# Split-precision row-sum matmul for the spatial gate, and a re-timed schedule of weight sums, roots and attention/output steps on Pool, ScalarE and VectorE

A Trainium2 kernel in raw Bass, reviewed for correctness before it was run.

## The reference

~~~python
import math
import jax, jax.numpy as jnp
from jax import lax
import numpy as np
D_MODEL = 1024
BATCH = 1
SEQ = 1024
DEPTH = 1
CHUNK = 64
D_MIX = D_MODEL
D_A = D_MIX // 2
H_A = 4
C_A = D_A // H_A
MIX_BLOCK = 128
D_B = D_MIX - D_A
HEAD_DIM = 64
H_B = D_B // HEAD_DIM
KV_B = 2
GQA = H_B // KV_B
WINDOW = 128
WIN_CHUNKS = WINDOW // CHUNK
N_BUCKETS = 32
MAX_DISTANCE = 128
IN_WIDTH = 2 * D_A + D_B + 2 * KV_B * HEAD_DIM
D_FF = -(-8 * D_MODEL // (3 * 256)) * 256
EPS = 1e-6
NEG = -1e30
kernel_name = "hybrid_sgu_swa_sink_t5_trunk"
def rms_norm(x, g):
    xf = x.astype(jnp.float32)
    y = xf * lax.rsqrt(jnp.mean(xf * xf, axis=-1, keepdims=True) + EPS)
    return (y * g.astype(jnp.float32)).astype(x.dtype)
def layer_norm(x, g, b):
    xf = x.astype(jnp.float32)
    mu = jnp.mean(xf, axis=-1, keepdims=True)
    var = jnp.mean(jnp.square(xf - mu), axis=-1, keepdims=True)
    y = (xf - mu) * lax.rsqrt(var + EPS)
    return (y * g.astype(jnp.float32) + b.astype(jnp.float32)).astype(x.dtype)
def t5_bucket(rel):
    nb = N_BUCKETS // 2
    bucket = (rel > 0).astype(jnp.int32) * nb
    n = jnp.abs(rel)
    max_exact = nb // 2
    large = max_exact + (jnp.log(jnp.maximum(n, 1).astype(jnp.float32) / max_exact)
                         / math.log(MAX_DISTANCE / max_exact) * (nb - max_exact)).astype(jnp.int32)
    large = jnp.minimum(large, nb - 1)
    return bucket + jnp.where(n < max_exact, n, large)
def spatial_gating(u, v, ln_g, ln_b, w_s, b_s):
    B, S, _ = v.shape
    u = jax.nn.gelu(u)
    v = layer_norm(jax.nn.gelu(v), ln_g, ln_b)
    vb = v.reshape(B, S // MIX_BLOCK, MIX_BLOCK, H_A, C_A)
    chunk_id = jnp.arange(MIX_BLOCK) // CHUNK
    mask = chunk_id[:, None] >= chunk_id[None, :]
    w = jnp.where(mask[None], w_s, jnp.zeros_like(w_s))
    mixed = jnp.einsum('hpq,bnqhc->bnphc', w, vb) + b_s.T[None, None, :, :, None]
    return u * mixed.reshape(B, S, D_A)
def window_sink_attention(q, k, v, sinks, rel_bias):
    B, S = q.shape[:2]
    NC = S // CHUNK
    W = WIN_CHUNKS * CHUNK
    qc = q.reshape(B, NC, CHUNK, KV_B, GQA, HEAD_DIM)
    def band(t):
        tc = t.reshape(B, NC, CHUNK, KV_B, HEAD_DIM)
        tp = jnp.pad(tc, ((0, 0), (WIN_CHUNKS - 1, 0), (0, 0), (0, 0), (0, 0)))
        return jnp.concatenate([tp[:, s:s + NC] for s in range(WIN_CHUNKS)], axis=2)
    kb, vb = band(k), band(v)
    logits = jnp.einsum('bnqkgd,bnjkd->bnkgqj', qc, kb,
                        preferred_element_type=jnp.float32) * (HEAD_DIM ** -0.5)
    qpos = jnp.arange(CHUNK)[:, None]
    jpos = jnp.arange(W)[None, :]
    rel = jpos - (WIN_CHUNKS - 1) * CHUNK - qpos
    bias = rel_bias[t5_bucket(rel)].astype(jnp.float32)
    bias = bias.transpose(2, 0, 1).reshape(KV_B, GQA, CHUNK, W)
    key_abs = jnp.arange(NC)[:, None] * CHUNK + jpos - (WIN_CHUNKS - 1) * CHUNK
    valid = key_abs >= 0
    logits = jnp.where(valid[None, :, None, None, None, :], logits + bias, NEG)
    sink = sinks.astype(jnp.float32).reshape(1, 1, KV_B, GQA, 1, 1)
    m = jnp.maximum(jnp.max(logits, axis=-1, keepdims=True), sink)
    p = jnp.exp(logits - m)
    denom = jnp.sum(p, axis=-1, keepdims=True) + jnp.exp(sink - m)
    out = jnp.einsum('bnkgqj,bnjkd->bnqkgd', (p / denom).astype(v.dtype), vb)
    return out.reshape(B, S, H_B * HEAD_DIM)
def setup_inputs(seed: int = 0) -> dict:
    key = jax.random.key(seed)
    ks = jax.random.split(key, 18)
    f32 = jnp.float32
    nrm = lambda k, shape, s: jax.random.normal(k, shape, f32) * s
    return {
        "x": nrm(ks[0], (BATCH, SEQ, D_MODEL), 1.0),
        "mix_norm_g": 1.0 + nrm(ks[1], (DEPTH, D_MODEL), 0.05),
        "w_in": nrm(ks[2], (DEPTH, D_MODEL, IN_WIDTH), D_MODEL ** -0.5),
        "sgu_ln_g": 1.0 + nrm(ks[3], (DEPTH, D_A), 0.05),
        "sgu_ln_b": nrm(ks[4], (DEPTH, D_A), 0.02),
        "sgu_w": nrm(ks[5], (DEPTH, H_A, MIX_BLOCK, MIX_BLOCK), MIX_BLOCK ** -0.5),
        "sgu_b": 1.0 + nrm(ks[6], (DEPTH, H_A, MIX_BLOCK), 0.1),
        "sinks": nrm(ks[7], (DEPTH, H_B), 0.5),
        "rel_bias": nrm(ks[8], (N_BUCKETS, H_B), 0.5),
        "group_norm_g": 1.0 + nrm(ks[9], (DEPTH, D_MIX), 0.05),
        "w_out": nrm(ks[10], (DEPTH, D_MIX, D_MODEL), D_MIX ** -0.5),
        "ffn_norm_g": 1.0 + nrm(ks[11], (DEPTH, D_MODEL), 0.05),
        "w_gate": nrm(ks[12], (DEPTH, D_MODEL, D_FF), D_MODEL ** -0.5),
        "w_up": nrm(ks[13], (DEPTH, D_MODEL, D_FF), D_MODEL ** -0.5),
        "w_down": nrm(ks[14], (DEPTH, D_FF, D_MODEL), D_FF ** -0.5),
        "final_norm_g": 1.0 + nrm(ks[15], (D_MODEL,), 0.05),
    }
def reference(x, mix_norm_g, w_in, sgu_ln_g, sgu_ln_b, sgu_w, sgu_b, sinks, rel_bias,
              group_norm_g, w_out, ffn_norm_g, w_gate, w_up, w_down, final_norm_g):
    B, S, _ = x.shape
    splits = [D_A, 2 * D_A, 2 * D_A + D_B, 2 * D_A + D_B + KV_B * HEAD_DIM]
    for l in range(DEPTH):
        h = rms_norm(x, mix_norm_g[l])
        proj = h @ w_in[l]
        u_a, v_a, q, k, v = jnp.split(proj, splits, axis=-1)
        y_a = spatial_gating(u_a, v_a, sgu_ln_g[l], sgu_ln_b[l], sgu_w[l], sgu_b[l])
        y_b = window_sink_attention(q.reshape(B, S, H_B, HEAD_DIM),
                                    k.reshape(B, S, KV_B, HEAD_DIM),
                                    v.reshape(B, S, KV_B, HEAD_DIM),
                                    sinks[l], rel_bias)
        y_a = rms_norm(y_a, group_norm_g[l, :D_A])
        y_b = rms_norm(y_b, group_norm_g[l, D_A:])
        x = x + jnp.concatenate([y_a, y_b], axis=-1) @ w_out[l]
        h = rms_norm(x, ffn_norm_g[l])
        x = x + (jax.nn.silu(h @ w_gate[l]) * (h @ w_up[l])) @ w_down[l]
    return rms_norm(x, final_norm_g)
_drawn_inputs = setup_inputs
def setup_inputs(seed=0):
    import zlib
    import numpy as np
    out = dict(_drawn_inputs(seed))
    spreads = {}
    factors = {'sgu_ln_g': 11.454, 'sgu_ln_b': 27.865, 'sinks': 46.696, 'sgu_b': 3.105}
    for name, (base, spread) in spreads.items():
        noise = np.random.default_rng([zlib.crc32(name.encode()), seed]).standard_normal(out[name].shape)
        drawn = base * np.exp(spread * noise) if base else spread * noise
        out[name] = __import__('jax').numpy.asarray(drawn.astype(out[name].dtype))
    for name, factor in factors.items():
        out[name] = (out[name] * factor).astype(out[name].dtype)
    return out
~~~

## The kernel before

This version passed the check below.

Parts that the change does not touch are left out, as marked.

~~~python
import concourse.bass as bass
from concourse import mybir
from contextlib import ExitStack
def bucket_runs(chunk, window, n_buckets, max_distance):
    nb = n_buckets // 2
    exact = nb // 2
    assert max_distance == exact * 2 ** ((nb - exact) // 2)
    def bucket(rel):
        n = abs(rel)
        far = n if n < exact else min(exact + (n * n // (exact * exact)).bit_length() - 1, nb - 1)
        return (nb if rel > 0 else 0) + far
    runs = []
    for at, rel in enumerate(range(1 - window, chunk)):
        if runs and runs[-1][0] == bucket(rel):
            runs[-1][2] = at + 1
        else:
            runs.append([bucket(rel), at, at + 1])
    return runs
def hybrid_trunk_layer(nc, x, xT, mix_gT, w_in, sgu_ln_g, sgu_ln_b, sgu_w, sgu_b, sinks, rel_bias,
                       group_norm_g, w_out, ffn_norm_g, w_gate, w_up, w_down, final_norm_g, out):
    F32, F32R = mybir.dt.float32, mybir.dt.float32r
    ALU, ACT, AX = mybir.AluOpType, mybir.ActivationFunctionType, mybir.AxisListType
    P = 128
    ROWS, D = x.shape
    T = ROWS // P
    K = D // P
    DA = sgu_ln_g.shape[0]
    HA = sgu_w.shape[0]
    NBUCK, HB = rel_bias.shape
    DH = (D - DA) // HB
    KV = 2
    G = HB // KV
    CH = 64
    NCH = ROWS // CH
    WIN = 2 * CH
    KW = CH + P
    FT = w_gate.shape[1] // P
    IT = FT // 2
    HALF = ROWS // 2
    EPS, NEG = 1e-6, -1e30
    SCALE = DH ** -0.5
    C = 512
    HT = T // 2
    assert T == 8 and K == 8 and HA == 4 and G == 4 and D == 2 * C and DA == C
    BASE = -(-(nc.sbuf_usable_end - nc.sbuf_bytes_remaining) // 64) * 64
# ... lines 46 to 61 left out
    w_lo = [at(f"w_lo{s}", 132 + 8 * s, [P, K, P], F32R) for s in range(2)]
    wv_raw = [at(f"wv_raw{j}", 144 + 4 * j, [P, 2, C]) for j in range(4)]
    raw = [at(f"raw{s}", 160 + 4 * s, [P, D]) for s in range(2)]
    vn = at("vn", 144, [P, HA, T, P])
    bsB = at("bsB", 188, [P, HA, P])
    sgu_raw = at("sgu_raw", 190, [P, HA, P])
    roots = [at("roots0", 184, [P, C]), at("roots1", 186, [P, C])]
    kT, vT = at("kT", 192, [P, CH + ROWS]), at("vT", 196.25, [P, CH + ROWS])
    ident = at("ident", 200.5, [P, P])
    small = at("small", 201, [P, 256])
    sgu_wT, Bc = at("sgu_wT", 202, [P, HA, P]), at("Bc", 204, [P, HA, P])
    NV = K + 2 * HA
    vecs, ones = at("vecs", 206, [NV, P]), at("ones", 206.5, [P, P])
    PR = ("P1", "P2", "P6", "P5", "P7", "P3", "P4")
    D_AT = {"D2": (64, 72, 176), "D1": (80, 88, 88), "D3": (0, 16, 16), "D4": (32, 48, 48)}
    D_hi = {n: at(f"{n}_hi", a[0], [P, 4, C], F32R) for n, a in D_AT.items()}
    D_raw = {n: at(f"{n}_raw", a[1], [P, 4, C]) for n, a in D_AT.items()}
    D_lo = {n: at(f"{n}_lo", a[2], [P, 4, C], F32R) for n, a in D_AT.items()}
    xb = at("xb", 168, [P, 4, C])
    GP, U, V = at("GP", 168, [P, 4, C]), at("U", 40, [P, 4, C]), at("V", 56, [P, 4, C])
    W = [at("W0", 190, [P, C]), at("W1", 30, [P, C])]
    s1 = [at(f"s1_{i}", 112 + 2 * i, [P, 4, P]) for i in range(4)]
    s2 = [at(f"s2_{i}", 120 + 2 * i, [P, 4, P]) for i in range(4)]
    stg = [at(f"stg{i}", 160 + 2 * i, [P, 4, P]) for i in range(4)]
    stg_x = [at(f"stg_x{k}", 160 + 2 * k, [P, C]) for k in range(4)]
# ... lines 87 to 96 left out
    S = at("S", 16, [P, KV, 2, 2, WIN])
# ... lines 98 to 109 left out
    QT = HT
# ... lines 111 to 115 left out
    COMBO_RAW = {"T1": T14_raw[:, :, 0], "T4": T14_raw[:, :, 1], "T2": T23_raw[:, :, 0], "T3": T23_raw[:, :, 1], "B22": B22_raw[:]}
    COMBO_LO = {"T1": T14_lo[:, :, 0], "T4": T14_lo[:, :, 1], "T2": T23_lo[:, :, 0], "T3": T23_lo[:, :, 1], "B22": B22_lo[:]}
    COMBO_HI = {n: at(n + "_hi", a, [P, QT, 4, P], F32R)[:] for n, a in (("T2", 8), ("T1", 16), ("T3", 32), ("T4", 40), ("B22", 48))}
    COMBO_HI.update(B11=B11[:, :, 0], B21=B21[:, :, 0])
    COMBO_LO.update(B11=B11[:, :, 1], B21=B21[:, :, 1])
    LO_AT = {"P1": (168, 172), "P2": (176, 180), "P3": (184, 186), "P4": (88, 92), "P5": (72, 76), "P6": (64, 68), "P7": (80, 84)}
    HI_AT = {"P1": (170, 174), "P2": (178, 182), "P3": (202, 204), "P4": (90, 94), "P5": (74, 78), "P6": (66, 70), "P7": (82, 86)}
# ... lines 123 to 132 left out
    WQ = C // 2
    wd = at("wd", 162, [P, 4, WQ])
    SLOTS_AT = (128, 136, 144, 152, 64, 72, 80, 112, 120, 88, 96, 104)
    NSLOT = len(SLOTS_AT)
# ... lines 137 to 142 left out
    Y = at("Y", 32, [P, T, D])
# ... lines 144 to 163 left out
    bias_dram = nc.dram_tensor("bias_by_offset", [CH, HB, KW], F32, kind="Internal")
    x2_dram = nc.dram_tensor("x2_rows", [T, P, D], F32, kind="Internal")
    a_dram = {n: nc.dram_tensor(f"act_{n}", [IT, P, C], F32, kind="Internal") for n in ("A11", "A12", "A22", "S1", "S2", "S3", "S4")}
    wT_dram = nc.dram_tensor("w_down_T", [IT, 4, P, C], F32, kind="Internal")
# ... lines 168 to 175 left out
    COL = {"k": 2 * DA + HB * DH, "v": 2 * DA + HB * DH + KV * DH}
    ITEMS = ["k", "v"]
    UNITS = [(c, h) for c in ITEMS for h in range(2)]
    IN_A = {"P1": (0, 0), "P2": (0, 1), "P7": (1, 0), "P3": (0, 1), "P4": (1, 1)}
    IN_BANK_A, IN_BANK_B = (0, 1, 2, 7), (5, 6)
    IN_ORDER = {p: (2, 3, 0, 1) if p == "P4" else (0, 1, 2, 3) for p in PR}
    CORNER_ORDER = {p: (2, 3, 0, 1) if p in ("P2", "P4") else (0, 1, 2, 3) for p in PR}
    BLOCK = (32, 32, 16, 16)
    IN_SLOT = tuple(n * b for n in (4, 2, 3) for b in BLOCK)
    D_SCALED, D_SPLITS = {"D2": 0, "D1": 4, "D3": 8, "D4": 16}, ("D2", "D1", "D3", "D4")
    COPIED, ADDED, CORNERS = ("P1", "P6", "P5"), ("P2", "P5", "P7", "P3"), ("P2", "P7", "P3", "P4")
    CORNER = {"P2": (0, 1), "P7": (1, 0), "P3": (0, 0), "P4": (1, 1)}
    GATES = ((0, 1), (2, 1), (1, 0), (3, 0), (0, 0), (2, 0), (1, 1), (3, 1))
    GATE_U = (GP[:, 2], GP[:, 3], V[:, 2], V[:, 3], U[:, 2], U[:, 3], W[0][:], W[1][:])
    SQUARE_TO = (1, 0, 2, 3, 0, 3, 0, 3)
    YA_SUMS = ((1, 0, 2), (2, 3, 4), (2, 0, 5), (2, 3, 6), (1, 0, 7), (1, 3, 8))
    YA_ROWS = (2, 3, 4, 5, 0, 1, 6, 7)
    YA_TOTALS = ((V[:, 2], 4), (roots[1], 6))
    IN_PRODUCTS, W_SPLITS, W_SUMS, D_SPLIT, IN_COPIES, IN_ADDS = 32, 30, 16, 16, 12, 16
# ... lines 195 to 200 left out
    def added_at(p, i):
        return 4 * ADDED.index(p) + i + 1
    def corner_at(p, i):
        return 4 + 4 * CORNERS.index(p) + CORNER_ORDER[p].index(i) + 1
    def in_bank(p, i):
        return IN_BANK_A[i] if p in ("P1", "P6", "P7", "P4") else IN_BANK_B[i % 2]
    OPENS = ("P1", "P2", "P5")
    ROWS_OF = {"P1": "B11", "P2": "B21", "P3": "B22", "P4": "T4", "P5": "T1", "P6": "T2", "P7": "T3"}
    IDX = {(p, m): 2 * n + m for n, p in enumerate(PR) for m in range(2)}
    NP = 2 * len(PR)
    PREP = [[("P1", 0), ("P1", 1), ("P2", 0), ("P6", 0), ("P2", 1), ("P6", 1)] + [(p, m) for p in ("P5", "P4", "P7", "P3") for m in range(2)]]
    PREP += [[(p, m) for p in ("P1", "P2", "P6", "P4", "P5", "P7", "P3") for m in range(2)]] * (IT - 1)
    SUMS = [[(n, m) for n in order for m in range(2)] for order in [("S1", "S2", "S4", "S3")] + [("S1", "S2", "S3", "S4")] * (IT - 1)]
    WD_AT = [[0]] + [[2 * i - 1, 2 * i] for i in range(1, IT - 1)] + [[2 * IT - 3, 2 * IT - 2, 2 * IT - 1]]
    OUT = [(0, 0), (0, 1)] + [u for r in range(T - 1) for u in ((r + 1, 0), (r + 1, 1), (r, 2), (r, 3))] + [(T - 1, 2), (T - 1, 3)]
    def out_at(r, n):
        return OUT.index((r, n)) + 1
    H2_BANK = {(r, kh): 7 for r in range(T) for kh in range(2)}
    H2_BANK.update({(T - 2, 1): 2, (T - 1, 0): 0, (T - 1, 1): 1})
    COMBOS = ("T1", "T3", "B22", "T4")
    BANK_A = ((3, 4), (2, 7))
    BANK_B, BANK_C = (5, 6), (0, 1)
    DOWN_BANK = {"P1": (2, 7, 5, 6), "P2": (3, 4, 0, 1)}
    DOWN_BANK.update(P6=DOWN_BANK["P1"], P7=DOWN_BANK["P1"], P4=DOWN_BANK["P1"], P5=DOWN_BANK["P2"], P3=DOWN_BANK["P2"])
    DOWN_A = {"P1": "A11", "P2": "A12", "P3": "S4", "P4": "A22", "P5": "S1", "P6": "S2", "P7": "S3"}
    DOWN_T = {"P5": 1, "P6": 3, "P7": 0, "P4": 2}
    DOWN_W = {"P1": (0, 0), "P2": (1, 0), "P3": (1, 1)}
    DOWN_Y = {"P1": (0, 0), "P2": (0, 0), "P6": (0, 1), "P5": (HT, 1), "P7": (HT, 1), "P3": (0, 1), "P4": (HT, 0)}
    STEPS = [(p, j) for p in PR for j in range(IT)]
    NSTEP = len(STEPS)
    AHEAD = 5
# ... lines 232 to 239 left out
    WARM = 15
    ROOT_BANK, MIX_BANK = (2, 7), (3, 4)
    STORES = [[slice(0, D)]] * (T - 1) + [[slice(0, C), slice(C, D)]]
    with ExitStack() as ctx:
        ps = ctx.enter_context(nc.psum_tensor("ps", [P, 8, C], F32))
        def sem(name):
            return ctx.enter_context(nc.semaphore(name))
# ... lines 247 to 256 left out
        LOADED = [16 if k == 0 else 32 for k in range(K)]
# ... lines 258 to 294 left out
        def _(sp):
# ... lines 296 to 315 left out
            for k in range(K):
                sp.dma_start(wv_raw[k // 2][:, k % 2, :], w_in_k[:, k, DA:2 * DA]).then_inc(block_in[k] if k else wv0_in, 16)
                xT_load(0, k)
            sp.dma_start(rel_rep[:].rearrange("p b h -> p (b h)"),
# ... lines 320 to 557 left out
        def _(pool):
            nc.gpsimd.memset(ident[:], 0.0).then_inc(ident_set, 1)
            nc.gpsimd.memset(minus_half, -0.5).then_inc(consts_ready, 1)
            pool.wait_ge(ident_set, 1)
            nc.gpsimd.affine_select(out=ident[:], in_=ident[:], compare_op=ALU.not_equal, fill=1.0, base=0,
                                    pattern=[[-1, P]], channel_multiplier=1).then_inc(ident_ready, 1)
            def root(src, ms, dst, n, mse, done, value):
                nc.gpsimd.tensor_scalar(ms, src, 1.0 / n, EPS, ALU.mult, ALU.add).then_inc(mse, 1)
                pool.wait_ge(mse, value)
                nc.gpsimd.tensor_tensor(dst, ms, minus_half[:, 0:dst.shape[1]], ALU.pow).then_inc(done, 1)
            def x_roots(h):
                cs = slice(HT * h, HT * h + HT)
                pool.wait_ge(x_sq, HT * h + HT)
                root(ssq_x[:, cs], ms_x[:, cs], rstd_x[:, cs], D, x_mse, x_rstd, h + 1)
            def v_root(r):
                pool.wait_ge(v_stats, r + 1)
                nc.gpsimd.tensor_scalar(ms_v[:, r:r + 1], mv_v[:, 2 * r + 1:2 * r + 2], EPS, None, ALU.add).then_inc(v_mse, 1)
                pool.wait_ge(v_mse, r + 1)
                nc.gpsimd.tensor_tensor(rstd_v[:, r:r + 1], ms_v[:, r:r + 1], minus_half[:, 0:1], ALU.pow).then_inc(v_rstd, 1)
            pool.wait_ge(consts_ready, 1)
            nc.gpsimd.memset(ones[:], 1.0).then_inc(zero_ready, 1)
            nc.gpsimd.memset(kT[:, 0:CH], 0.0).then_inc(zero_ready, 1)
            nc.gpsimd.memset(vT[:, 0:CH], 0.0).then_inc(zero_ready, 1)
            pool.wait_ge(rel_in, 16)
            runs = bucket_runs(CH, WIN, NBUCK, 128)
            for n, (b, lo, hi) in enumerate(runs):
                last = nc.gpsimd.tensor_copy(by_offset[:, :, lo:hi],
                                             rel_rep[:, b, :].unsqueeze(2).to_broadcast([CH, HB, hi - lo]))
                if n == len(runs) // 3:
                    x_roots(0)
                    for r in range(HT):
                        v_root(r)
            last.then_inc(rel_built, 1)
# ... lines 591 to 613 left out
            def gate(g):
                h, half = GATES[g]
                if g == 0:
                    pool.wait_ge(ya_mixed, 2 * HA)
                pool.wait_ge(u_ready, g + 1)
                slot = vn[:, h, HT * half:HT * half + HT].rearrange("p t n -> p (t n)")
# ... lines 620 to 646 left out
            rootA(0)
            def w_sum(i, n, m):
                sub = nc.gpsimd.tensor_tensor
                if n == "S1":
# ... lines 651 to 654 left out
                elif n == "S2":
# ... lines 656 to 658 left out
                    else:
                        pool.wait_ge(A12_in[m], 32)
                    pool.wait_ge(w_summed, summed_at(i, "S1", m))
                    sub(w_r["P6", m][:], w_r["P5", m][:], (w_r["P1", m] if i else A11x[m])[:], ALU.subtract).then_inc(w_summed, 1)
                elif n == "S3":
# ... lines 664 to 666 left out
                else:
                    pool.wait_ge(A12_in[m], 16 * (i + 2))
                    if i:
                        pool.wait_ge(prod_done, done_at(i - 1, "P3", m))
                    pool.wait_ge(w_summed, summed_at(i, "S2", m))
                    sub(w_r["P3", m][:], w_r["P2", m][:], w_r["P6", m][:], ALU.subtract).then_inc(w_summed, 1)
            def yb_sums(r):
                pool.wait_ge(yb_squared, r + 1)
                nc.gpsimd.tensor_tensor(yb_sq[:, 0:2], yb_sq[:, 0:2], yb_sq[:, 2:4], ALU.add).then_inc(yb_halved, 1)
                pool.wait_ge(yb_halved, r + 1)
                if r:
                    pool.wait_ge(yb_T, r)
                nc.gpsimd.tensor_tensor(yb_sum4[:], yb_sq[:, 0], yb_sq[:, 1], ALU.add).then_inc(yb_summed, 1)
            yb_sums(0)
            for r in range(T):
                if r == T - 1:
                    pool.wait_ge(out_done, out_at(T - 1, 1))
                    for n, m in SUMS[0][:2]:
                        w_sum(0, n, m)
                if r >= 1:
                    pool.wait_ge(x2_sq, r)
                    root(ssq2[:, r - 1:r], ms2[:, r - 1:r], rstd2[:, r - 1:r], D, ms2_ready, rstd2_ready, r)
                pool.wait_ge(yb_totalled, r + 1)
                root(ssqB[:, r:r + 1], msB[:, r:r + 1], rB[:, r:r + 1], DA, msB_ready, rB_ready, r + 1)
                if r + 2 < T:
                    yb_sums(r + 1)
                if r == 0:
                    rootA(1)
            for n, m in SUMS[0][2:5]:
                w_sum(0, n, m)
            def wd_sums(q):
                n = 4 * q
                pool.wait_ge(wd_in, 32 * (q + 1))
                for d, x, y in ((1, 1, 0), (3, 3, 1), (2, 2, 3), (0, 3, 0)):
                    nc.gpsimd.tensor_tensor(wd[:, d, :], wd[:, x, :], wd[:, y, :], ALU.subtract).then_inc(wd_summed, 1)
                    n += 1
                    pool.wait_ge(wd_summed, n)
            def a_sums(i):
                pool.wait_ge(a_ready, 4 * i + 3)
                if i:
                    pool.wait_ge(A12_S_out, 80 * i)
                nc.gpsimd.tensor_tensor(Q1[:], U2[:], U5[:], ALU.add).then_inc(a_summed, 1)
                if i:
                    pool.wait_ge(A12_S_out, 80 * i)
                pool.wait_ge(a_summed, 4 * i + 1)
                nc.gpsimd.tensor_tensor(Q2[:], Q1[:], U1[i % 2][:], ALU.subtract).then_inc(a_summed, 1)
                nc.gpsimd.tensor_tensor(U2[:], U1[i % 2][:], U2[:], ALU.subtract).then_inc(a_summed, 1)
                if i:
                    pool.wait_ge(A12_S_out, 80 * i)
                pool.wait_ge(a_ready, 4 * i + 4)
                pool.wait_ge(a_summed, 4 * i + 2)
                nc.gpsimd.tensor_tensor(Q4[:], U4[:], Q2[:], ALU.subtract).then_inc(a_summed, 1)
            pool.wait_ge(x2_sq, T)
            root(ssq2[:, T - 1:T], ms2[:, T - 1:T], rstd2[:, T - 1:T], D, ms2_ready, rstd2_ready, T)
# ... lines 721 to 739 left out
            pool.wait_ge(half_sq, HT)
            nc.gpsimd.tensor_scalar(ms_h, ssq_h, 1.0 / D, EPS, ALU.mult, ALU.add).then_inc(half_mse, 1)
            pool.wait_ge(half_mse, 1)
            for r in range(HT, T - 1):
                pool.wait_ge(ssq_ready, r + 1)
                nc.gpsimd.tensor_scalar(ms_f[:, r:r + 1], ssq_f[:, r:r + 1], 1.0 / D, ms_h[:, r - HT:r - HT + 1], ALU.mult, ALU.add).then_inc(fin_mse, 1)
                pool.wait_ge(fin_mse, r + 1)
                nc.gpsimd.tensor_tensor(rstd_f[:, r:r + 1], ms_f[:, r:r + 1], minus_half[:, 0:1], ALU.pow).then_inc(fin_rstd, 1)
            pool.wait_ge(fin_mse, T)
            nc.gpsimd.tensor_tensor(rstd_f[:, T - 1:T], ms_f[:, T - 1:T], minus_half[:, 0:1], ALU.pow).then_inc(fin_rstd, 1)
        @block.tensor
        def _(pe):
            mm = nc.tensor.matmul
            def split_mm(dst, lhs, rhs, start, stop, onto=False):
                mm(dst, lhs[0], rhs[0], start=start, stop=False, skip_group_check=onto)
                mm(dst, lhs[0], rhs[1], start=False, stop=False, skip_group_check=onto)
# ... lines 756 to 789 left out
            for k in range(2, K):
                gate_block(0, k)
                if k == 5:
                    pe.wait_ge(setup_in, 112)
                    for h in range(HA):
                        last = nc.tensor.transpose(ps[:, 5, h * P:(h + 1) * P], sgu_raw[:, h, :], ident[:])
                    last.then_inc(setup_T, 1)
                    nc.tensor.transpose(ps[:, 4, 0:NV], vecs[:], ident[0:NV, 0:NV]).then_inc(setup_T, 1)
            pe.wait_ge(gains_ready, 1)
            pe.wait_ge(wT_copied, 1)
            for k in range(K):
                gate_block(1, k)
                if k == 4:
                    pe.wait_ge(wT_ready, 1)
                    pe.wait_ge(zero_ready, 3)
                    pe.wait_ge(v_ready, HT)
                    mm(ps[:, 3, :], ones[:], sgu_wT[:].rearrange("q h p -> q (h p)"), start=True, stop=True).then_inc(rowsum_done, 1)
                    roots_T(0)
            def unit(j):
                c, half = UNITS[j]
                pe.wait_ge(w_split, ITEMS.index(c) + 1)
                if j >= 2:
                    pe.wait_ge(c_out, j - 1)
                s = ITEMS.index(c)
                for k in range(K):
                    last = split_mm(ps[:, j % 2, :], (w_hi[s][:, k], w_lo[s][:, k]), (hT_hi[half][:, k], hT_lo[half][:, k]), k == 0, k == K - 1)
                last.then_inc(prod_done, 1)
            IN_ROWS = {"P1": (hT_hi[1][:, 0:4], hT_lo[1][:, 0:4]), "P2": (hT_hi[1][:, 4:8], hT_lo[1][:, 4:8]), "P3": (hT_hi[0][:, 4:8], hT_lo[0][:, 4:8])}
            IN_ROWS.update({p: (D_hi[n][:], D_lo[n][:]) for p, n in (("P6", "D2"), ("P5", "D1"), ("P7", "D3"), ("P4", "D4"))})
# ... lines 819 to 876 left out
            def value_windows(w):
                if w < 2:
                    pe.wait_ge(ya_mixed, 2 * HA)
                else:
                    pe.wait_ge(vwin_ready, w - 1)
# ... lines 882 to 1109 left out
        def _(act_e):
# ... lines 1111 to 1301 left out
            def probabilities(r):
# ... lines 1303 to 1313 left out
                yield
            def probs_to_sbuf(r, ci):
                act_e.wait_ge(p_T, 2 * r + ci + 1)
                if r:
# ... lines 1318 to 1336 left out
            def yb_square_last():
                act_e.wait_ge(yb_T, T)
                act_e.wait_ge(yb_totalled, T - 1)
                actv(ps[:, 6, :], ps[:, 6, :], ACT.Square, accum_out=ssqB[:, T - 1:T]).then_inc(yb_totalled, 1)
            def woB_piece(t):
                tile = IN_ORDER["P4"][t]
# ... lines 1343 to 1347 left out
                elif t == 3:
                    act_e.wait_ge(ya_gated, 6)
                actv(woB_hi[:, t, :], woB_raw[tile][:], ACT.Copy, scale=grp_g[:, HA + t:HA + t + 1]).then_inc(wo_hi_ready, 1)
            def x2_square(r):
                act_e.wait_ge(out_added, out_at(r, 3))
# ... lines 1353 to 1355 left out
            def h2_split(r, kh):
# ... lines 1357 to 1359 left out
                if r == 0:
                    act_e.wait_ge(*((ya_ready, 2 * HA) if kh else (wo_split, 2 * HA)))
                if r < HT:
                    actv((B11, B21)[kh][:, r, 0].rearrange(flat), src, ACT.Copy)
# ... lines 1364 to 1377 left out
            def weight_hi(i, p, m):
# ... lines 1379 to 1388 left out
                else:
                    act_e.wait_ge(w_summed, summed_at(i, {"P5": "S1", "P6": "S2", "P7": "S3", "P3": "S4"}[p], m))
                    if i == 0 and p == "P3":
                        act_e.wait_ge(x2n_ready, T)
                src = A22s[m] if p == "P4" else w_r[p, m]
                actv(w_h[p, m][:], src[:], ACT.Copy).then_inc(w_hi_ready, 1)
            for _half in probabilities(0):
                pass
            u_gelu(4)
            u_gelu(5)
            u_gelu(6)
            ya_square(4)
            ya_hi_rows(4)
            probs_to_sbuf(0, 0)
            ya_square(5)
            ya_hi_rows(5)
            u_gelu(7)
            probs_to_sbuf(0, 1)
            woB_piece(0)
            yb_to_sbuf(0)
            for _half in probabilities(1):
                pass
            yb_square(0)
            ya_square(6)
            ya_square(7)
            woB_piece(1)
            woB_piece(2)
            for r in range(T):
                if r + 1 < T:
                    probs_to_sbuf(r + 1, 0)
# ... lines 1419 to 1453 left out
            def copy_product(i, n):
# ... lines 1455 to 1482 left out
                else:
# ... lines 1484 to 1487 left out
                    else:
                        act_e.wait_ge(w_summed, summed_at(0, "S3", 0))
                actv(dst[:], ps[:, bank(i, p, m), :], ACT.Copy).then_inc(copied, 1)
            def gate_silu(i, n):
# ... lines 1492 to 1589 left out
        def _(dve):
# ... lines 1591 to 1598 left out
            def wv_block(k):
                dve.wait_ge(wv_hi_ready, k + 1)
                tt(wv_lo[:, k, :], wv_raw[k // 2][:, k % 2, :], wv_hi[:, k, :].bitcast(F32), ALU.subtract).then_inc(wv_split, 1)
            def v_normal(r):
                dve.wait_ge(v_ready, r + 1)
# ... lines 1604 to 1608 left out
            def v_centre(r):
                dve.wait_ge(v_rstd, r + 1)
                ts(vn[:, :, r, :], v_sb[r % 4][:].rearrange("p (h n) -> p h n", h=HA), mv_v[:, 2 * r:2 * r + 1], rstd_v[:, r:r + 1], ALU.subtract, ALU.mult).then_inc(vn_ready, 1)
            def item(c):
                n = ITEMS.index(c)
                dve.wait_ge(w_hi_ready, n + 1)
                tt(w_lo[n][:].rearrange("p k n -> p (k n)"), raw[n][:], w_hi[n][:].rearrange("p k n -> p (k n)").bitcast(F32), ALU.subtract).then_inc(w_split, 1)
            def woA_piece(m):
                dve.wait_ge(wo_hi_ready, m + 1)
                if m == 0:
                    dve.wait_ge(prod_done, in_at("P5", 3))
                stt(woA_lo[:, m, :], raw[m % 2][:], grp_g[:, m:m + 1], woA_hi[:, m, :].bitcast(F32), ALU.mult, ALU.subtract).then_inc(wo_split, 1)
            def setup_copies():
                dve.wait_ge(setup_T, 2)
                copy(gains, ps[:, 4, 0:NV]).then_inc(gains_ready, 1)
                copy(sgu_wT[:].rearrange("p h n -> p (h n)"), ps[:, 5, :]).then_inc(wT_copied, 1)
                dve.wait_ge(wT_copied, 1)
                nc.vector.memset(sgu_wT[CH:P, :, 0:CH], 0.0).then_inc(wT_ready, 1)
            def offsets():
                dve.wait_ge(rowsum_done, 1)
                dve.wait_ge(gains_ready, 1)
                dve.wait_ge(setup_in, 112)
                for h in range(HA):
                    last = stt(Bc[:, h, :], ps[:, 3, h * P:(h + 1) * P], ln_b[:, h:h + 1], bsB[:, h, :], ALU.mult, ALU.add)
                last.then_inc(Bc_ready, 1)
                for ci in range(2):
                    for t2 in range(2):
                        rows = slice(t2 * CH, (t2 + 1) * CH)
                        last = ts(neg_sink[rows].rearrange("p (g c a) -> p g c a", g=KV, c=2)[:, :, ci, :],
                                  sinks_rep[rows].rearrange("p (g a b) -> p g a b", g=KV, a=2)[:, :, :, t2], -1.0, None, ALU.mult)
                last.then_inc(sinks_ready, 1)
# ... lines 1640 to 1662 left out
            def evict(j):
# ... lines 1664 to 1667 left out
                if j == 0:
                    dve.wait_ge(zero_ready, 3)
                tt((kT if c == "k" else vT)[:, rows], ps[:, j % 2, :], roots[half][:], ALU.mult).then_inc(c_out, 1)
            def in_weight_lo(p, i):
                dve.wait_ge(w_hi_ready, in_split_at(p, i))
                hi, lo = (wA_hi[i], wA_lo[i]) if p in ("P1", "P6", "P7") else (wB_hi[i], (s2_lo if p == "P4" else wB_lo)[i])
                src = {"P1": wA_raw, "P2": wB_raw, "P6": s2, "P5": s1, "P7": wA_raw, "P3": s1, "P4": s2}[p][i]
                tt(lo[:], src[:], hi[:].bitcast(F32), ALU.subtract).then_inc(w_split, 1)
            def d_to_lo(n, k):
                dve.wait_ge(combo_hi, 4 * D_SPLITS.index(n) + k + 1)
                if n == "D1":
                    dve.wait_ge(d_summed, 4 + k + 1)
                tt(D_lo[n][:, k], D_raw[n][:, k], D_hi[n][:, k].bitcast(F32), ALU.subtract).then_inc(combo_ready, 1)
            def ya_mix(m):
                h, half = m // 2, m % 2
# ... lines 1683 to 1687 left out
            def product_add(p, i):
# ... lines 1689 to 1692 left out
                dst = {"P2": GP, "P5": U, "P7": V, "P3": U}[p]
                tt(dst[:, i], ps[:, in_bank(p, i), :], dst[:, i], ALU.add).then_inc(c_summed, 1)
            def corner(p, i):
                f, half = CORNER[p]
# ... lines 1697 to 1709 left out
                else:
                    tt(GATE_U[2 * CORNERS.index(p) + i - 2], src, roots[half][:], ALU.mult).then_inc(c_out, 1)
            def ya_lo_rows(g):
                h, half = GATES[g]
                rows = slice(HT * half, HT * half + HT)
                dve.wait_ge(ya_hi_ready, YA_ROWS.index(g) + 1)
                tt(ya[:, rows, 1, h, :], vn[:, h, rows], ya[:, rows, 0, h, :].bitcast(F32), ALU.subtract).then_inc(ya_ready, 1)
            def ya_sum(n):
                dst, src, squared = YA_SUMS[n]
                dve.wait_ge(ya_squared, squared)
                dve.wait_ge(ya_summed, n)
                tt(roots[1][:] if n == 5 else V[:, dst], V[:, dst], V[:, src], ALU.add).then_inc(ya_summed, 1)
            def ya_total_sums(half):
                dve.wait_ge(ya_total, half + 1)
# ... lines 1724 to 1834 left out
            def yb_totals(r):
                dve.wait_ge(yb_T, r + 1)
                nc.vector.tensor_reduce(ssqB[:, r:r + 1], ps[:, 6, 0:P], AX.X, ALU.add).then_inc(yb_totalled, 1)
            def woB_piece(t):
                dve.wait_ge(wo_hi_ready, HA + t + 1)
                if t == 2:
                    dve.wait_ge(ya_summed, 6)
                stt(woB_lo[:, t, :], woB_raw[IN_ORDER["P4"][t]][:], grp_g[:, HA + t:HA + t + 1], woB_hi[:, t, :].bitcast(F32), ALU.mult, ALU.subtract).then_inc(wo_split, 1)
            def add_out(r, n):
                u, h = out_at(r, n) - 1, n % 2
                cs = slice(h * C, (h + 1) * C)
# ... lines 1846 to 1850 left out
                if n == 2:
                    dve.wait_ge(rB_ready, r + 1)
                    dve.wait_ge(out_added, out_at(r, 1))
                scale = (rA if n < 2 else rB)[:, r:r + 1]
                stt(xr[r % 3][:, cs], ps[:, u % 3, :], scale, xr[r % 3][:, cs], ALU.mult, ALU.add).then_inc(out_added, 1)
            def norm_x2(r):
# ... lines 1857 to 1865 left out
                stt(x2n[:], xr[r % 3][:], rstd2[:, r:r + 1], ffn_gB[:], ALU.mult, ALU.mult).then_inc(x2n_ready, 1)
            def h2_lo(r, kh):
                flat = "p k n -> p (k n)"
                if r < HT:
                    dve.wait_ge(combo_raw, 2 * r + kh + 1)
                    hi, lo = ((B11, B21)[kh][:, r, hl].rearrange(flat) for hl in range(2))
                    tt(lo, ps[:, 7, :], hi.bitcast(F32), ALU.subtract).then_inc(h2_ready, 1)
                    return
                t = r - HT
                T1, T4, T2 = (x.rearrange(flat) for x in (T14_raw[:, t, 0], T14_raw[:, t, 1], T23_raw[:, t, 0]))
                dve.wait_ge(combo_raw, 2 * r + kh + 1)
                if kh == 0:
                    tt(T1, ps[:, H2_BANK[r, kh], :], T1, ALU.subtract).then_inc(h2_ready, 1)
                else:
                    dve.wait_ge(h2_ready, 2 * r + (r < T - 1))
                    tt(T2, ps[:, H2_BANK[r, kh], :], T1, ALU.subtract).then_inc(T2_raw, 1)
                    if r < T - 2:
                        h2_T3(r)
                    dve.wait_ge(T2_raw, t + 1)
                    tt(T4, T4, T2, ALU.subtract).then_inc(T4_raw, 1)
            def h2_T3(r):
                T3 = T23_raw[:, r - HT, 1].rearrange("p k n -> p (k n)")
                dve.wait_ge(combo_raw, 2 * r + 2)
                tt(T3, ps[:, H2_BANK[r, 1], :], T3, ALU.subtract).then_inc(h2_ready, 1)
            def T2_to_lo(t):
                flat = "p k n -> p (k n)"
# ... lines 1892 to 1895 left out
            def combo_to_lo(n):
                c = "p t k n -> p t (k n)"
                dve.wait_ge(combo_hi, D_SPLIT + HT + COMBOS.index(n) + 1)
                tt(COMBO_LO[n].rearrange(c), COMBO_RAW[n].rearrange(c), COMBO_HI[n].rearrange(c).bitcast(F32), ALU.subtract).then_inc(combo_ready, 1)
            def weight_lo(i, p, m):
                dve.wait_ge(w_hi_ready, split_at(i, p, m))
                if p == "P1" and i:
                    dve.wait_ge(w_summed, summed_at(i, "S3", m))
                elif p == "P2":
                    dve.wait_ge(w_summed, summed_at(i, "S4", m))
                elif p == "P5":
                    dve.wait_ge(w_summed, summed_at(i, "S2", m))
                elif p == "P6":
                    dve.wait_ge(w_summed, summed_at(i, "S4", m))
                src = A22s[m] if p == "P4" else w_r[p, m]
                tt(w_l[p, m][:], src[:], w_h[p, m][:].bitcast(F32), ALU.subtract).then_inc(w_split, 1)
            add_bias(0)
            in_weight_lo("P4", 2)
# ... lines 1914 to 1930 left out
            ya_sum(2)
            ya_sum(3)
            yb_lo(0)
            woB_piece(0)
            ya_total_sums(0)
            normal_probs(1)
            ya_sum(4)
            ya_sum(5)
            add_out(0, 0)
            add_out(0, 1)
            add_out(1, 0)
            for r in range(T):
                if r:
                    norm_x2(r - 1)
                if r and r + 1 < T:
                    add_out(r + 1, 0)
                if r + 1 < T:
                    yb_totals(r)
                if r + 2 < T:
                    add_bias(r + 2)
                    maxima(r + 2)
                if r == 0:
                    for t in range(1, G):
                        woB_piece(t)
                if r + 1 < T:
                    if r:
                        h2_lo(r - 1, 0)
                    add_out(r + 1, 1)
                    if r == 0:
                        normal_probs(2)
                    yb_lo(r + 1)
                if r == 0:
                    ya_total_sums(1)
                elif r + 2 < T:
                    normal_probs(r + 2)
                add_out(r, 2)
                if r and r + 1 < T:
                    h2_lo(r - 1, 1)
                add_out(r, 3)
                if r == 0:
                    for g in YA_ROWS[HT:]:
                        ya_lo_rows(g)
                if r == T - 2:
                    T2_to_lo(0)
                    T2_to_lo(1)
                if r == T - 3:
                    weight_lo(0, "P1", 0)
                    weight_lo(0, "P1", 1)
            weight_lo(0, "P2", 0)
            weight_lo(0, "P6", 0)
            norm_x2(T - 1)
            h2_lo(T - 2, 0)
            h2_lo(T - 2, 1)
            weight_lo(0, "P2", 1)
            def sum_product(i, n):
# ... lines 1986 to 1989 left out
                dve.wait_ge(copied, IN_COPIES + 6 * i + (1, 5, 3)[g] + m)
                tt(dst[:], ps[:, bank(i, p, m), :], dst[:], ALU.add).then_inc(c_summed, 1)
            def gate(i, n):
                dve.wait_ge(silu_done, 4 * i + n + 1)
                if n < 3:
                    u = (U1[i % 2], U5, U2)[n]
                    dve.wait_ge(c_summed, IN_ADDS + 6 * i + 2 * n + 2)
                    tt(u[:], (G1, G5, G2)[n][:], u[:], ALU.mult).then_inc(a_ready, 1)
                else:
                    dve.wait_ge(prod_done, done_at(i, "P4", 1))
# ... lines 2000 to 2002 left out
                    else:
                        dve.wait_ge(w_summed, summed_at(0, "S3", 1))
                    tt(U4[:], ps[:, bank(i, "P4", 1), :], G5[:], ALU.mult).then_inc(a_ready, 1)
            def step_to_lo(s):
                n = s % NSLOT
                dve.wait_ge(step_hi, 2 * s + 1)
                tt(ra_lo[n][:], ra[n][:], ra_hi[n][:].bitcast(F32), ALU.subtract)
                dve.wait_ge(step_hi, 2 * s + 2)
                tt(rb_lo[n][:], rb[n][:], rb_hi[n][:].bitcast(F32), ALU.subtract).then_inc(step_split, 1)
            for i in range(IT):
                nxt = i + 1 if i + 1 < IT else None
# ... lines 2014 to 2115 left out
_INS = ["x", "xT", "mix_gT", "w_in", "sgu_ln_g", "sgu_ln_b", "sgu_w", "sgu_b", "sinks", "rel_bias",
        "group_norm_g", "w_out", "ffn_norm_g", "w_gate", "w_up", "w_down", "final_norm_g"]
def kernel(**inputs):
# ... lines 2119 to 2126 left out
    for name in _INS:
# ... lines 2128 to 2131 left out
        args.append(nc.dram_tensor(f"in_{name}", a.shape, _mybir.dt.from_np(a.dtype), kind="ExternalInput").ap())
    shape = arrays["in_x"].shape
    out = nc.dram_tensor("out_0", shape, _mybir.dt.float32, kind="ExternalOutput").ap()
# ... lines 2135 to 2138 left out
~~~

## The change

The row sums of the masked spatial-gating weights move from one fp32 matmul to two fp32r matmuls over a high and a low part, with the all-ones stationary operand kept as fp32r. The Pool queue computes the last row's `rB` root earlier, does the S2 sums of the first feed-forward step inside the row loop, and takes the second step's sums in the order S1, S3, S2, S4 so that the `P1` weights can be split sooner. ScalarE and VectorE steps in the attention and output loop are reordered so that values other engines wait for appear earlier.

~~~diff
--- before.py
+++ after.py
@@ -70,9 +70,10 @@
     ident = at("ident", 200.5, [P, P])
     small = at("small", 201, [P, 256])
     sgu_wT, Bc = at("sgu_wT", 202, [P, HA, P]), at("Bc", 204, [P, HA, P])
     NV = K + 2 * HA
-    vecs, ones = at("vecs", 206, [NV, P]), at("ones", 206.5, [P, P])
+    vecs, ones = at("vecs", 206, [NV, P]), at("ones", 206.5, [P, P], F32R)
+    sgu_hi, sgu_lo = at("sgu_hi", 176, [P, HA, P], F32R), at("sgu_lo", 178, [P, HA, P], F32R)
     PR = ("P1", "P2", "P6", "P5", "P7", "P3", "P4")
     D_AT = {"D2": (64, 72, 176), "D1": (80, 88, 88), "D3": (0, 16, 16), "D4": (32, 48, 48)}
     D_hi = {n: at(f"{n}_hi", a[0], [P, 4, C], F32R) for n, a in D_AT.items()}
     D_raw = {n: at(f"{n}_raw", a[1], [P, 4, C]) for n, a in D_AT.items()}
@@ -209,9 +210,9 @@
     IDX = {(p, m): 2 * n + m for n, p in enumerate(PR) for m in range(2)}
     NP = 2 * len(PR)
     PREP = [[("P1", 0), ("P1", 1), ("P2", 0), ("P6", 0), ("P2", 1), ("P6", 1)] + [(p, m) for p in ("P5", "P4", "P7", "P3") for m in range(2)]]
     PREP += [[(p, m) for p in ("P1", "P2", "P6", "P4", "P5", "P7", "P3") for m in range(2)]] * (IT - 1)
-    SUMS = [[(n, m) for n in order for m in range(2)] for order in [("S1", "S2", "S4", "S3")] + [("S1", "S2", "S3", "S4")] * (IT - 1)]
+    SUMS = [[(n, m) for n in order for m in range(2)] for order in [("S1", "S2", "S4", "S3"), ("S1", "S3", "S2", "S4")] + [("S1", "S2", "S3", "S4")] * (IT - 2)]
     WD_AT = [[0]] + [[2 * i - 1, 2 * i] for i in range(1, IT - 1)] + [[2 * IT - 3, 2 * IT - 2, 2 * IT - 1]]
     OUT = [(0, 0), (0, 1)] + [u for r in range(T - 1) for u in ((r + 1, 0), (r + 1, 1), (r, 2), (r, 3))] + [(T - 1, 2), (T - 1, 3)]
     def out_at(r, n):
         return OUT.index((r, n)) + 1
@@ -574,9 +575,9 @@
                 nc.gpsimd.tensor_scalar(ms_v[:, r:r + 1], mv_v[:, 2 * r + 1:2 * r + 2], EPS, None, ALU.add).then_inc(v_mse, 1)
                 pool.wait_ge(v_mse, r + 1)
                 nc.gpsimd.tensor_tensor(rstd_v[:, r:r + 1], ms_v[:, r:r + 1], minus_half[:, 0:1], ALU.pow).then_inc(v_rstd, 1)
             pool.wait_ge(consts_ready, 1)
-            nc.gpsimd.memset(ones[:], 1.0).then_inc(zero_ready, 1)
+            nc.gpsimd.memset(ones[:].bitcast(F32), 1.0).then_inc(zero_ready, 1)
             nc.gpsimd.memset(kT[:, 0:CH], 0.0).then_inc(zero_ready, 1)
             nc.gpsimd.memset(vT[:, 0:CH], 0.0).then_inc(zero_ready, 1)
             pool.wait_ge(rel_in, 16)
             runs = bucket_runs(CH, WIN, NBUCK, 128)
@@ -682,19 +683,23 @@
                 if r == T - 1:
                     pool.wait_ge(out_done, out_at(T - 1, 1))
                     for n, m in SUMS[0][:2]:
                         w_sum(0, n, m)
+                    pool.wait_ge(yb_totalled, r + 1)
+                    root(ssqB[:, r:r + 1], msB[:, r:r + 1], rB[:, r:r + 1], DA, msB_ready, rB_ready, r + 1)
+                    for n, m in SUMS[0][2:4]:
+                        w_sum(0, n, m)
                 if r >= 1:
                     pool.wait_ge(x2_sq, r)
                     root(ssq2[:, r - 1:r], ms2[:, r - 1:r], rstd2[:, r - 1:r], D, ms2_ready, rstd2_ready, r)
-                pool.wait_ge(yb_totalled, r + 1)
-                root(ssqB[:, r:r + 1], msB[:, r:r + 1], rB[:, r:r + 1], DA, msB_ready, rB_ready, r + 1)
+                if r < T - 1:
+                    pool.wait_ge(yb_totalled, r + 1)
+                    root(ssqB[:, r:r + 1], msB[:, r:r + 1], rB[:, r:r + 1], DA, msB_ready, rB_ready, r + 1)
                 if r + 2 < T:
                     yb_sums(r + 1)
                 if r == 0:
                     rootA(1)
-            for n, m in SUMS[0][2:5]:
-                w_sum(0, n, m)
+            w_sum(0, *SUMS[0][4])
             def wd_sums(q):
                 n = 4 * q
                 pool.wait_ge(wd_in, 32 * (q + 1))
                 for d, x, y in ((1, 1, 0), (3, 3, 1), (2, 2, 3), (0, 3, 0)):
@@ -799,12 +804,13 @@
             pe.wait_ge(wT_copied, 1)
             for k in range(K):
                 gate_block(1, k)
                 if k == 4:
-                    pe.wait_ge(wT_ready, 1)
+                    pe.wait_ge(wT_ready, 3)
                     pe.wait_ge(zero_ready, 3)
                     pe.wait_ge(v_ready, HT)
-                    mm(ps[:, 3, :], ones[:], sgu_wT[:].rearrange("q h p -> q (h p)"), start=True, stop=True).then_inc(rowsum_done, 1)
+                    mm(ps[:, 3, :], ones[:], sgu_hi[:].rearrange("q h p -> q (h p)"), start=True, stop=False)
+                    mm(ps[:, 3, :], ones[:], sgu_lo[:].rearrange("q h p -> q (h p)"), start=False, stop=True).then_inc(rowsum_done, 1)
                     roots_T(0)
             def unit(j):
                 c, half = UNITS[j]
                 pe.wait_ge(w_split, ITEMS.index(c) + 1)
@@ -1401,10 +1407,10 @@
             ya_hi_rows(4)
             probs_to_sbuf(0, 0)
             ya_square(5)
             ya_hi_rows(5)
+            probs_to_sbuf(0, 1)
             u_gelu(7)
-            probs_to_sbuf(0, 1)
             woB_piece(0)
             yb_to_sbuf(0)
             for _half in probabilities(1):
                 pass
@@ -1623,8 +1629,12 @@
                 copy(gains, ps[:, 4, 0:NV]).then_inc(gains_ready, 1)
                 copy(sgu_wT[:].rearrange("p h n -> p (h n)"), ps[:, 5, :]).then_inc(wT_copied, 1)
                 dve.wait_ge(wT_copied, 1)
                 nc.vector.memset(sgu_wT[CH:P, :, 0:CH], 0.0).then_inc(wT_ready, 1)
+                dve.wait_ge(wT_ready, 1)
+                copy(sgu_hi[:], sgu_wT[:]).then_inc(wT_ready, 1)
+                dve.wait_ge(wT_ready, 2)
+                tt(sgu_lo[:], sgu_wT[:], sgu_hi[:].bitcast(F32), ALU.subtract).then_inc(wT_ready, 1)
             def offsets():
                 dve.wait_ge(rowsum_done, 1)
                 dve.wait_ge(gains_ready, 1)
                 dve.wait_ge(setup_in, 112)
@@ -1939,17 +1949,21 @@
             add_out(0, 0)
             add_out(0, 1)
             add_out(1, 0)
             for r in range(T):
+                if r in (0, 1, T - 2):
+                    yb_totals(r)
+                if r == T - 1:
+                    add_out(r, 2)
                 if r:
                     norm_x2(r - 1)
+                if r + 2 < T:
+                    add_bias(r + 2)
+                    if r > 1:
+                        yb_totals(r)
+                    maxima(r + 2)
                 if r and r + 1 < T:
                     add_out(r + 1, 0)
-                if r + 1 < T:
-                    yb_totals(r)
-                if r + 2 < T:
-                    add_bias(r + 2)
-                    maxima(r + 2)
                 if r == 0:
                     for t in range(1, G):
                         woB_piece(t)
                 if r + 1 < T:
@@ -1962,12 +1976,15 @@
                 if r == 0:
                     ya_total_sums(1)
                 elif r + 2 < T:
                     normal_probs(r + 2)
-                add_out(r, 2)
-                if r and r + 1 < T:
+                if r < T - 1:
+                    add_out(r, 2)
+                if r == T - 2:
                     h2_lo(r - 1, 1)
                 add_out(r, 3)
+                if 0 < r < T - 2:
+                    h2_lo(r - 1, 1)
                 if r == 0:
                     for g in YA_ROWS[HT:]:
                         ya_lo_rows(g)
                 if r == T - 2:
~~~

## The check

The check is the build for the chip, then a run in the instruction-level simulator with its race detector on. The run must end, and the outputs must be finite and agree with the reference within bounds. The ways it can end:

A. it passes
B. a data race: two accesses to the same memory (SBUF, PSUM or DRAM) that nothing orders, a PSUM bank conflict among them
C. a semaphore race: a wait that different increments can meet, or an increment or clear that is not ordered with a wait and can change what the wait sees
D. deadlock or hang: instructions wait on each other for ever, whether the build finds the cycle, the simulator stops, or the run times out
E. NaN or inf turns up in an output or on the way
F. wrong values: finite, but they differ from the reference by more than the check allows
G. a read of memory that was never written or still holds another tile's data, or an access out of bounds
H. the build refuses the kernel: no space, an operand or instruction that the hardware rules do not allow, or a check of the builder such as low-precision accumulation
I. the chip stops the program with an error

## The review, before the run

**FFN weight sums, `w_r["P1", m]` (least trusted).** `SUMS[1]` goes from S1, S2, S3, S4 to S1, S3, S2, S4. Every wait phrased as "after S3" or "after S2" has to be rechecked for i = 1.

- S2 on Pool reads A11 for i ≥ 1: `sub(w_r["P6", m][:], w_r["P5", m][:], (w_r["P1", m] if i else A11x[m])[:], ALU.subtract)`.
- The VectorE split of P1 writes `w_l["P1", m]` after `if p == "P1" and i: dve.wait_ge(w_summed, summed_at(i, "S3", m))`.
- The allocation of `w_r` and `w_l` is not shown, but the waits imply that low parts overwrite their raw tiles. P2 waits for S4, which reads `w_r["P2"]`. P5 waits for S2, which reads `w_r["P5"]`. P6 waits for S4, which reads `w_r["P6"]`. P7 and P3 feed no later sum and wait for none.
- Step 0 confirms it: `weight_lo(0, "P1", ...)` runs at r = T-3, before S2, and S2 then needs the separate copy `A11x`. That copy would be pointless if the raw tile survived.

Counted from the first entry of `SUMS`, with eight sums per step, the old order at i = 1 put S2 at 11 and 12 and S3 at 13 and 14. Waiting for S3 therefore covered S2's read. The new count puts S3 at 11 and 12 and S2 at 13 and 14.

VectorE can now pass its wait for S3 and overwrite `w_r["P1", 0]` while S2 for m = 0 has not yet read it. The same holds for m = 1 at 12 against 14. The other visible wait in `weight_lo` is `w_hi_ready`, which says ScalarE has read the raw tile and nothing about Pool. P1 is first in `PREP[1]`, so no earlier split on VectorE has waited for S2 of step 1. The Pool read and the VectorE write look unordered. Steps 2 and later keep the old order and stay safe.

**Other waits on these sums.** P5 after S2, P2 and P6 after S4, and ScalarE's high parts each after their own sum still hold at i = 1. S4 after S2 holds. The S3 branch is partly hidden; a wait on S2 there would now deadlock, though three lines suggest only a product wait and the subtraction.

**Row-sum operands.** VectorE writes `sgu_hi` after `wT_ready` 1 and `sgu_lo` after 2, and PE waits for 3. There are three increments from one engine in order, so the count is exact. The tiles take 176 to 180 KiB, inside `D2_lo` (176 to 184). `offsets()` waits for `rowsum_done` on VectorE; the position of the D2 split after it is hidden, but D2 belongs to the later P6 product. Earlier tenants of 176 are not visible.

**fp32r numerics.** 1.0 is exact in the `ones` tile, high plus low keeps precision, and the flags are start then stop on bank 3. The memset through `.bitcast(F32)` could meet a builder rule on unrounded fp32r inputs; the risk is small.

**Pool at r = 7.** The order is S1, `yb_totalled` 8, root, S2, then `x2_sq` 7. `rB_ready` still rises once per row, because the normal path is skipped with `if r < T - 1`. S1 and S2 account for four sums, and `SUMS[0][4]` follows as the fifth, as before. `out_done` at (T-1, 1) still precedes both sums.

**VectorE loop.** The add order still follows `OUT`: (7,0), (7,1), (6,2), (6,3), (7,2), (7,3). `yb_totals` runs for r = 0 to 6 exactly once: r = 0, 1 and 6 first, and 2 to 5 after `add_bias`. `h2_lo(r-1, 1)` runs once for r = 1 to 6. `add_out(7, 2)` before `norm_x2(6)` needs `rB_ready` 8, which Pool no longer holds behind `x2_sq` 7, so there is no visible cycle. PE order is partly hidden, which leaves some deadlock risk.

**ScalarE.** Moving `probs_to_sbuf(0, 1)` ahead of `u_gelu(7)` is safe unless PE's second transpose waits for that gelu.

Chances: A 0.14, B 0.67, C 0.02, D 0.07, E 0.01, F 0.03, G 0.02, H 0.04, I 0.00.

Forecast: B

## The result

The version read memory that it had not written, or went out of bounds.

~~~text
RuntimeError: Attempt to read data for sbuf tensor P1_raw0_193 (id: 150) accessed memory that's potentially conflicting with
  - P1_lo0_207 (line 52, 
~~~

## The repair

A later version passed the same check. Against the failing version:

~~~diff
--- before.py
+++ after.py
@@ -205,19 +205,20 @@
         return 4 + 4 * CORNERS.index(p) + CORNER_ORDER[p].index(i) + 1
     def in_bank(p, i):
         return IN_BANK_A[i] if p in ("P1", "P6", "P7", "P4") else IN_BANK_B[i % 2]
     OPENS = ("P1", "P2", "P5")
     ROWS_OF = {"P1": "B11", "P2": "B21", "P3": "B22", "P4": "T4", "P5": "T1", "P6": "T2", "P7": "T3"}
     IDX = {(p, m): 2 * n + m for n, p in enumerate(PR) for m in range(2)}
     NP = 2 * len(PR)
     PREP = [[("P1", 0), ("P1", 1), ("P2", 0), ("P6", 0), ("P2", 1), ("P6", 1)] + [(p, m) for p in ("P5", "P4", "P7", "P3") for m in range(2)]]
     PREP += [[(p, m) for p in ("P1", "P2", "P6", "P4", "P5", "P7", "P3") for m in range(2)]] * (IT - 1)
-    SUMS = [[(n, m) for n in order for m in range(2)] for order in [("S1", "S2", "S4", "S3"), ("S1", "S3", "S2", "S4")] + [("S1", "S2", "S3", "S4")] * (IT - 2)]
+    SUMS = [[(n, m) for n in order for m in range(2)] for order in [("S1", "S2", "S4", "S3")] + [("S1", "S2", "S3", "S4")] * (IT - 1)]
+    SUMS[1] = [(n, m) for m in range(2) for n in ("S1", "S2", "S3")] + [("S4", m) for m in range(2)]
     WD_AT = [[0]] + [[2 * i - 1, 2 * i] for i in range(1, IT - 1)] + [[2 * IT - 3, 2 * IT - 2, 2 * IT - 1]]
     OUT = [(0, 0), (0, 1)] + [u for r in range(T - 1) for u in ((r + 1, 0), (r + 1, 1), (r, 2), (r, 3))] + [(T - 1, 2), (T - 1, 3)]
     def out_at(r, n):
         return OUT.index((r, n)) + 1
     H2_BANK = {(r, kh): 7 for r in range(T) for kh in range(2)}
     H2_BANK.update({(T - 2, 1): 2, (T - 1, 0): 0, (T - 1, 1): 1})
     COMBOS = ("T1", "T3", "B22", "T4")
     BANK_A = ((3, 4), (2, 7))
     BANK_B, BANK_C = (5, 6), (0, 1)
~~~

## Why

The fault is the new order of the second step's weight sums, `("S1", "S3", "S2", "S4")`. VectorE's permission to overwrite the raw `P1` weights was tied to S3. The earlier version ran S2 before S3, so a wait on S3 covered S2 as well.

For i ≥ 1, Pool's S2 reads the raw tile: `sub(w_r["P6", m][:], w_r["P5", m][:], (w_r["P1", m] if i else A11x[m])[:], ALU.subtract)`. VectorE's split writes `w_l["P1", m]` after `w_hi_ready` and, for that product, `if p == "P1" and i: dve.wait_ge(w_summed, summed_at(i, "S3", m))`. The tool reports a read of `P1_raw0` in bytes that conflict with `P1_lo0`, so the low part lies over the raw tile.

`summed_at` is not shown. The counts below start at the first entry of `SUMS`, leaving out the offset `W_SUMS`, and take one increment per entry, with eight used by step 0:

- Before: S1 at 9 and 10, S2 at 11 and 12, S3 at 13 and 14. The `P1` split for m = 0 waited for 13, and S2 for m = 0 had finished at 11.
- Failing: S1 at 9 and 10, S3 at 11 and 12, S2 at 13 and 14. The split for m = 0 waits for 11, while S2 for m = 0 is increment 13. For m = 1 the split waits for 12 and S2 is 14.

On Pool, S2 for m = 0 comes after both S3 sums. Once S3 for m = 0 has raised the count to 11, `w_summed` no longer holds VectorE. Pool still has S3 for m = 1 to do before it reaches S2.

VectorE can therefore write `P1_lo0` in that interval, and S2 then reads `P1_raw0` from bytes that now belong to `P1_lo0`. The simulator refuses a read of bytes that belong to another tile, so the case is G. The missing order would equally allow a data race, but the read was refused first.

The repair changes only `SUMS`. Its working line is `SUMS[1] = [(n, m) for m in range(2) for n in ("S1", "S2", "S3")] + [("S4", m) for m in range(2)]`. The order becomes S1, S2, S3 for m = 0 at 9, 10, 11, the same for m = 1 at 12, 13, 14, then S4 at 15 and 16.

The split for m = 0 waits for 11, past S2 at 10. For m = 1 it waits for 14, past S2 at 13. This cures the fault, because the existing wait again implies that S2 has read the tile. S3 for m = 0 still comes at 11, so the early `P1` split is kept for that half.

The line that restores the general list only gives the other steps the order they already had. The two-part row-sum matmul, the moved roots, and the ScalarE and VectorE reordering are unchanged in the later version that passed, so none of them causes this failure by itself.

The message is cut off and names neither the instruction nor the trip. That the reader is S2 of step 1 follows from the code and from the repair. A conflict for m = 1 follows from the same counts, but no run shows it. Keeping the failing order and making the `P1` split wait for S2 at i = 1 may be another repair (not run).

## On a chip

Yes: the owner check that stopped the run is the simulator's, so on a chip S2 could compute `P6` from the low part of `P1` in place of the raw weights, and S4, which subtracts `P6`, would carry the error into `P3`, giving finite wrong values with no error raised. This rests on the code, and on the Trainium skill's "Trainium Architecture — The Big Picture", which says engines run in parallel and unsynchronised access to the same memory is a real hazard; it was not run on a chip.

## The review in hindsight

The review named the cause exactly and chose another letter. The deciding step was the recount: "The new count puts S3 at 11 and 12 and S2 at 13 and 14", set against the `P1` wait on S3. It also inferred the raw and low overlap, with the raw tiles' allocation left out, from the pattern of waits and from the separate `A11x` copy. The tool's message confirmed the overlap for `P1`, m = 0.

The step that led to B was "The Pool read and the VectorE write look unordered." That sentence is right, and the review had already said that VectorE could overwrite the tile before S2 read it. It did not ask how the simulator would report such a late read. Pool's order is S3 for m = 0, S3 for m = 1, then S2 for m = 0, so VectorE has the length of a Pool sum to write first. `P1_raw0` and `P1_lo0` are separate tensors that share bytes, so a read through the raw one after that write is a read of another tile's data. G was given only 0.02, though it is the same hazard with the write landing first.

## What to carry to other kernels

When the order of counted steps on one engine changes, recompute every wait that names one of them, and list which earlier reads that wait was covering without saying so. A wait on "after S3" says nothing about a counted read that comes later than S3; check each reader of the buffer against the count, and check readers outside the count for a wait of their own. When two named tensors share bytes, also work out which access is likely to land first, because a late read of the old tensor may be refused as a read of another tile's data before any race is reported.
